# A change to a kernel

A Trainium2 kernel in raw Bass. Each change is traced through the code before it is run; then its result is given, and at the end why.

## The inputs

From the reference program:

~~~python
D_MODEL = 1024
BATCH = 1
SEQ = 1024
DEPTH = 2
DEC_BATCH = 1
DEC_SEQ = 64
PAST_LEN = 256
CHUNK = 64
Q_BLOCK = 128
N_EVEN = (DEPTH + 1) // 2
N_ODD = DEPTH // 2
HEAD_DIM = 64
H_A = 4
DK_A = HEAD_DIM
DV_A = 2 * HEAD_DIM
H_B = 8
DK_B = HEAD_DIM
H_C = D_MODEL // HEAD_DIM
C_PAST_CHUNKS = 8
C_BAND_PAST = C_PAST_CHUNKS * CHUNK
REL_CLIP = 256
D_FF = 4 * D_MODEL
NORM_EPS = 1e-6
A_QK = H_A * 2 * DK_A
A_V = H_A * DV_A
B_QK = H_B * DK_B
D_IN_EVEN = 2 * A_QK + A_V + 3 * B_QK + H_B
D_MIX = A_V + B_QK
NEG_INF = -1e30
kernel_name = 'hybrid_streaming_encoder_step'
_drawn_inputs = setup_inputs
def setup_inputs(seed: int = 0) -> dict:
    key = jax.random.key(seed)
    ks = jax.random.split(key, 32)
    def nrm(k, shape, scale=1.0):
        return scale * jax.random.normal(k, shape, jnp.float32)
    w_c = min(C_BAND_PAST, PAST_LEN)
    return {
        'x_prompt': nrm(ks[0], (BATCH, SEQ, D_MODEL)),
        'x_sample': nrm(ks[1], (DEC_BATCH, DEC_SEQ, D_MODEL)),
        'cache_a_k': nrm(ks[2], (N_EVEN, DEC_BATCH, PAST_LEN, H_A, 2 * DK_A)),
        'cache_a_v': nrm(ks[3], (N_EVEN, DEC_BATCH, PAST_LEN, H_A, DV_A)),
        'cache_b_k': nrm(ks[4], (N_EVEN, DEC_BATCH, PAST_LEN, H_B, DK_B)),
        'cache_b_v': nrm(ks[5], (N_EVEN, DEC_BATCH, PAST_LEN, H_B, DK_B)),
        'cache_b_logf': jax.nn.log_sigmoid(2.0 + nrm(ks[6], (N_EVEN, DEC_BATCH, PAST_LEN, H_B), 0.5)),
        'cache_c_k': nrm(ks[7], (N_ODD, DEC_BATCH, w_c, H_C, HEAD_DIM)),
        'cache_c_v': nrm(ks[8], (N_ODD, DEC_BATCH, w_c, H_C, HEAD_DIM)),
        'w_in_even': nrm(ks[9], (N_EVEN, D_MODEL, D_IN_EVEN), D_MODEL ** -0.5),
        'b_forget': 2.0 + nrm(ks[10], (N_EVEN, H_B), 0.1),
        'lam_q1': nrm(ks[11], (N_EVEN, DK_A), 0.1),
        'lam_k1': nrm(ks[12], (N_EVEN, DK_A), 0.1),
        'lam_q2': nrm(ks[13], (N_EVEN, DK_A), 0.1),
        'lam_k2': nrm(ks[14], (N_EVEN, DK_A), 0.1),
        'subln_g': 1.0 + nrm(ks[15], (N_EVEN, DV_A), 0.05),
        'w_out_even': nrm(ks[16], (N_EVEN, D_MIX, D_MODEL), D_MIX ** -0.5),
        'w_in_odd': nrm(ks[17], (N_ODD, D_MODEL, 3 * D_MODEL), D_MODEL ** -0.5),
        'rel_bias': nrm(ks[18], (N_ODD, H_C, 2 * REL_CLIP + 1), 0.5),
        'w_out_odd': nrm(ks[19], (N_ODD, D_MODEL, D_MODEL), D_MODEL ** -0.5),
        'g_pre_mix': 1.0 + nrm(ks[20], (DEPTH, D_MODEL), 0.05),
        'g_post_mix': 1.0 + nrm(ks[21], (DEPTH, D_MODEL), 0.05),
        'g_pre_ffn': 1.0 + nrm(ks[22], (DEPTH, D_MODEL), 0.05),
        'g_post_ffn': 1.0 + nrm(ks[23], (DEPTH, D_MODEL), 0.05),
        'w_ffn_up': nrm(ks[24], (DEPTH, D_MODEL, D_FF), D_MODEL ** -0.5),
        'w_ffn_down': nrm(ks[25], (DEPTH, D_FF, D_MODEL), D_FF ** -0.5),
    }
def setup_inputs(seed=0):
    import zlib
    import numpy as np
    out = dict(_drawn_inputs(seed))
    spreads = {}
    factors = {}
    for name, (base, spread) in spreads.items():
        noise = np.random.default_rng([zlib.crc32(name.encode()), seed]).standard_normal(out[name].shape)
        drawn = base * np.exp(spread * noise) if base else spread * noise
        out[name] = __import__('jax').numpy.asarray(drawn.astype(out[name].dtype))
    for name, factor in factors.items():
        out[name] = (out[name] * factor).astype(out[name].dtype)
    return out
~~~

## The kernel

This version passes the check below. Parts that the changes do not touch are left out, as marked.

~~~python
import concourse.bass as bass
from concourse import mybir
from contextlib import ExitStack, contextmanager
P = 128
D_MODEL, D_FF = 1024, 4096
KT_D = D_MODEL // P
N_PROMPT, N_SAMPLE, N_CACHE = 1024, 64, 256
TOK = N_PROMPT + N_SAMPLE
CHUNKS = [(0, 384), (384, 384), (768, 320)]
GROUPS = 8
FF_GROUPS = 8
KCOLS = N_PROMPT + N_CACHE + N_SAMPLE
QCOLS = TOK + 64
C_BAND = 640
SAMPLE = 8
# ... lines 16 to 40 left out
def block_of(kind, b):
    if b == SAMPLE:
        n = N_CACHE + N_SAMPLE
        return N_PROMPT, N_PROMPT, n, {"A": 1024 - 3 * P, "B": N_PROMPT, "C": C_BAND - 3 * P}[kind]
    n = P * (b + 1) if kind != "C" else min(C_BAND, P * (b + 1))
    k0 = P * (b + 1) - n
    return P * b, k0, n, {"A": 1024 - n, "B": k0, "C": C_BAND - n}[kind]
def banks_of(n):
    return -(-n // 512)
def key_tiles(kind, b):
    _, k0, n, _ = block_of(kind, b)
    first = SAMPLE if b == SAMPLE else k0 // P
    return [(o, min(P, n - o), first + o // P) for o in range(0, n, P)]
class Section:
    def __init__(self, kind, layer, reps, per, units=0, att="", g0=0, proj=False, f=0, last=False, nxt=0):
        self.kind, self.layer, self.reps, self.per = kind, layer, reps, per
        self.units = units
        self.att, self.g0, self.proj = att, g0, proj
        self.f, self.last, self.nxt = f, last, nxt
        self.base, self.unit, self.loaded = {}, 0, 0
# ... lines 61 to 63 left out
        return sum(len(slot) for slot in self.slots[:max(s, 0)])
# ... lines 65 to 77 left out
    def at(self, i, name, k=0):
        v = self.base.get(name, 0) + k
        return v if self.reps == 1 else i * self.per.get(name, 0) + v
# ... lines 81 to 93 left out
FROM_ONE = ("S", "ttr", "T", "tA", "tD", "pv", "oe", "oa", "ot", "ost")
def make_sections():
# ... lines 96 to 112 left out
    for layer in (0, 1):
# ... lines 114 to 130 left out
    base, unit, loaded = add(dict(whi=4, wlo=4), quad, {name: 1 for name in FROM_ONE}), 0, 4
    for s in out:
        s.base, s.unit, s.loaded = dict(base), unit, loaded
        unit += s.reps * s.units
        loaded += s.reps * s.per["wlo"]
        base = add(base, {name: v * s.reps for name, v in s.per.items()})
    assert base["wlo"] == unit == loaded
    return out, base, unit
SECTIONS, TOTALS, UNITS = make_sections()
def section(kind, layer, last=False):
    return next(s for s in SECTIONS if s.kind == kind and s.layer == layer and (not last or s.last))
NORMS = {0: dict(pre=("pre_mix", 0)), 1: dict(post=("post_mix", 0), pre=("pre_ffn", 0)),
         2: dict(post=("post_ffn", 0), pre=("pre_mix", 1)), 3: dict(post=("post_mix", 1), pre=("pre_ffn", 1)),
         4: dict(post=("post_ffn", 1))}
JOBS = [(n, c, part) for n in range(5)
        for c, part in (((0, "post"), (0, "pre"), (1, "post"), (2, "post"), (1, "pre"), (2, "pre")) if n % 2 else
                        ((0, "post"), (1, "post"), (2, "post"), (0, "pre"), (1, "pre"), (2, "pre"))) if part in NORMS[n]]
GAINS = [(which, layer) for which in ("pre_mix", "post_mix", "pre_ffn", "post_ffn") for layer in (0, 1)]
def nth_of(n, c, part):
    return [j for j in JOBS if j[2] == part].index((n, c, part))
AFTER_OUT = {
    "act": dict(post_rq=(-7.3, 1.3, 5.5), pre_hi0=(-5.75, 2.75, 7.4), pre_sq0=(-5.25, 3.25, 7.9), pre_hi1=(-4.8, 3.7, 8.4),
                pre_sq1=(-4.3, 4.2, 8.9), pre_rq=(-0.3, 8.3, 12.1)),
    "dve": dict(post_st=(-6.9, 1.5, 6.0), post_x0=(-6.75, 2.0, 6.4), post_x1=(-5.75, 2.75, 7.4), pre_lo0=(-4.75, 3.75, 8.4),
                pre_lo1=(-4.1, 4.95, 8.5), pre_red0=(-4.2, 6.05, 9.2), pre_red1=(-4.15, 6.1, 9.25), pre_st=(-0.05, 8.7, 12.6)),
    "pe": dict(post_stat=(-7.75, 0.75, 5.5), pre_stat=(-0.5, 8.25, 12.5)),
    "pool": dict(post_store=(-4.9, 3.6, 8)),
}
# ... lines 159 to 172 stand in the diff
    plan = AT_END if n == 4 else AFTER_OUT if n % 2 else AFTER_FF
    at = [(t, c, what) for what, ticks in plan[engine].items() for c, t in enumerate(ticks)]
    return [(c, what) for t, c, what in sorted(at) if start <= t < end]
SQUARES = {1: 2 * KT_D, 2: 3 * KT_D, 3: 2 * KT_D, 4: 3 * KT_D}
def squares_at(n, t=0):
    return sum(SQUARES[k] for k in range(1, n)) + t
# ... lines 179 to 182 left out
NORM_ON = 9
NORM_ON_FF = 5
OUT_TICK = 11
def build_program(nc, x_in, w_in, gains_in, subg_in, bf_in, lam_in, kcache, vcache, logf_cache, alibi, rel_bias,
                  ident_in, below_in, above_in, y_out, k_out, v_out, logf_out, vband_out):
# ... lines 188 to 190 left out
    with ctx:
# ... lines 192 to 204 left out
        ident, mean = own("ident", [P, P]), own("mean", [P, P])
# ... lines 206 to 213 left out
        stats = own("stats", [P, 14])
# ... lines 215 to 218 left out
        XRES, _ = place("XRES", r, [P, 8 * TOK])
        U, _ = place("U", r, [P, 8 * TOK], f32r)
        ACC, z = place("ACC", r + xb, [P, 8 * TOK])
        QT, z1 = place("QT", z, [P, TOK])
        KT, z1 = place("KT", z1, [P, KCOLS])
        VT, z1 = place("VT", z1, [P, TOK])
        TU, z2 = place("TU", z, [P, 2, 384])
        TS, _ = place("TS", z2, [P, 2, 384])
# ... lines 227 to 231 left out
        Qh, a = place("Qh", r, [P, QCOLS], f32r)
        Ql, a = place("Ql", a, [P, QCOLS], f32r)
        Kh, a = place("Kh", a, [P, KCOLS], f32r)
        Kl, a = place("Kl", a, [P, KCOLS], f32r)
# ... lines 236 to 243 left out
        ZF, _ = place("ZF", f0, [8, KCOLS])
        FA, _ = place("FA", f0 + KCOLS * 4, [8, KCOLS])
# ... lines 246 to 251 left out
        NC, _ = place("NC", f0 - KCOLS * 4, [8, KCOLS])
        RB0, _ = place("RB0", z + (TOK + KCOLS + 384) * 4, [16, 513])
        RB1, _ = place("RB1", z + (2 * TOK + KCOLS) * 4, [16, 768])
        x_scr = [nc.dram_tensor(f"x_scr{n}", (P, 8 * TOK), f32).ap() for n in range(3)]
        o_scr = nc.dram_tensor("o_scr", (GROUPS, P, TOK), f32).ap()
# ... lines 257 to 259 left out
        ps = ctx.enter_context(nc.psum_tensor("ps", [P, 8, 512], f32))
        def semaphore(name):
            return ctx.enter_context(nc.semaphore("s_" + name))
        names = ("D evA evD "
                 "ld0 ld1 ld2 whi wlo "
                 "qkhi qklo kc vc kst vst bias cm "
                 "S ttr ex ri sc cs comb "
                 "T tA tD pv oe "
                 "ms rs on2 ot oa "
                 "ost os0 os1 os2 os3 ohi olo o7h o7l "
                 "uhi um uu").split()
# ... lines 271 to 277 stand in the diff
            if not isinstance(value, int) or value > 0:
                eng.wait_ge(sem[name], value)
        @contextmanager
        def runs(eng, sec):
            if sec.reps == 1:
                yield None
# ... lines 284 to 286 left out
        def ct(buf, c, k, n=1):
            o, w = CHUNKS[c]
            return buf[:, 8 * o + k * w:8 * o + (k + n) * w]
        def gain(which, k):
            j = KT_D * GAINS.index(which) + k
            return G[:, j:j + 1]
        def norms_over(eng, first_attention):
            n = 0 if first_attention.layer == 0 else 2
            for name, each in (("hl", 2), ("ps", 1)):
                wait(eng, name, each * (nth_of(n, 2, "pre") + 1))
            eng.wait_ge(sem["rf"], JOBS.index((n, 2, "pre")) + 1)
            for c in range(3):
                wait(eng, f"xst{c}", 16 * n)
# ... lines 300 to 316 left out
        def _(sp):
            def load_unit(sec, i, k, u, prev):
                n = sec.pick(i, sec.loaded + k, sec.per["wlo"])
                wait(sp, "wlo", sec.pick(i, sec.loaded + k - prev + 1, sec.per["wlo"]))
# ... lines 321 to 342 left out
            for sec in SECTIONS:
                if sec.kind == "T0":
                    wait(sp, "uu", sec.at(None, "uu"))
                    sp.dma_start(KT[:, N_PROMPT:N_PROMPT + N_CACHE], kcache[GROUPS * sec.layer, :, :]).then_inc(sem["kc"], 16)
                    for u in range(3):
                        load_unit(sec, None, u, u, (1, 4, 4)[u] if sec.layer == 0 else 3)
                    if sec.layer == 0:
                        sp.wait_ge(sem["ps"], 3)
                        sp.dma_start(LF[:, N_PROMPT:N_PROMPT + N_CACHE], logf_cache).then_inc(sem["fl"], 16)
# ... lines 352 to 355 left out
                elif sec.kind == "ATT":
                    first = sec.g0 % GROUPS == 0
# ... lines 358 to 374 left out
                    def values(sec, i):
                        wait(sp, "pv", sec.at(i, "pv"))
                        sp.dma_start(V[:, 8:10, :], vcache[sec.g0 + i, :, :, :]).then_inc(sem["vc"], 16)
                    for i in range(sec.reps):
# ... lines 379 to 394 left out
                        wait(sp, "evD", sec.at(i, "evD"))
                        sp.wait_ge(sem["kc"], sec.at(i, "kc"))
                        sp.dma_start(k_out[g, :, :], KT[:, :]).then_inc(sem["kst"], 16)
                        sp.dma_start(v_out[g, :, :], VT[:, :]).then_inc(sem["vst"], 16)
                        if sec.proj:
                            for u in range(3):
                                load_unit(sec, i, u, u, 3)
                            sp.wait_ge(sem["qkhi"], sec.at(i, "qkhi", 2))
                            sp.wait_ge(sem["qklo"], sec.at(i, "qklo", 2))
                            sp.wait_ge(sem["kst"], sec.at(i, "kst", 16))
                            sp.dma_start(KT[:, N_PROMPT:N_PROMPT + N_CACHE], kcache[g + 1, :, :]).then_inc(sem["kc"], 16)
                            after = (sec, i + 1) if i + 1 < sec.reps else (SECTIONS[SECTIONS.index(sec) + 1], 0)
                            bias(*after)
                            if not after[0].proj:
                                sp.wait_ge(sem["D"], sec.at(i, "D", 7))
# ... lines 410 to 413 left out
                            sp.dma_start(o_scr[g % GROUPS, :, :], OT[:, :]).then_inc(sem["ost"], 16)
# ... lines 415 to 419 left out
                elif sec.kind == "OUT":
                    load_quad(sec, None, 0)
                    load_quad(sec, None, 4)
                else:
                    with runs(sp, sec) as i:
                        load_quad(sec, i, 0)
                        load_quad(sec, i, 4, sec.nxt)
            o, w = CHUNKS[2]
            for k in range(0, KT_D, 2):
# ... lines 429 to 434 stand in the diff
            sp.wait_ge(sem["fnc"], 16)
            sp.wait_ge(sem["toep"], 16)
            sp.wait_ge(sem["vb"], 16)
            for c in range(3):
                sp.wait_ge(sem[f"xst{c}"], 48 if c == 2 else 64)
        @block.gpsimd
        def _(pool):
            def lo_unit(sec, i, k, u):
                pool.wait_ge(sem["whi"], sec.pick(i, sec.loaded + k + 1, sec.per["wlo"]))
                pool.tensor_tensor(WL[u][:, :], WS[STAGE[u]][:, :], WH[u][:, :].bitcast(f32), ALU.subtract)\
                    .then_inc(sem["wlo"], 1)
            def norm(n, c, what):
                o, w = CHUNKS[c]
                cols = slice(8 * o, 8 * (o + w))
                if what == "post_load" and n in (2, 4):
                    pool.wait_ge(sem["D"], section("FF", n // 2 - 1, True).at(None, "D", 12 + (8 * (c + 1) if n == 2 else 0)))
                    pool.wait_ge(sem[f"xst{c}"], 16 * (n - 1))
                    dst = ct(XRES, c, 0, 8) if n == 2 else ct(XH, c, 0, 8).bitcast(f32)
                    pool.dma_start(dst, x_scr[n - 2][:, cols]).then_inc(sem[f"xl{c}"], 16)
                elif what == "post_a1":
# ... lines 455 to 463 stand in the diff
            def norm_at(n, tick):
                for c, what in norm_pieces("pool", n, tick, tick + 1):
                    norm(n, c, what)
            def sum_square(n, t):
                c, first = square_of(n, t)
                o, w = CHUNKS[c]
                pool.wait_ge(sem["sqo"], squares_at(n, t + 1))
                if first:
                    pool.tensor_copy(PSO[:, o:o + w], SQ[:, t % 2, 0:w]).then_inc(sem["sum"], 1)
                else:
                    pool.wait_ge(sem["sum"], squares_at(n, t))
                    pool.tensor_tensor(PSO[:, o:o + w], PSO[:, o:o + w], SQ[:, t % 2, 0:w], ALU.add).then_inc(sem["sum"], 1)
            pool.memset(mean[:, :], 0.5 / D_MODEL).then_inc(sem["ones"], 1)
# ... lines 477 to 479 left out
            pool.wait_ge(sem["ps"], 3)
            pool.memset(ZZ[:, :], 0.0).then_inc(sem["zz"], 1)
            for sec in SECTIONS:
# ... lines 483 to 485 left out
                elif sec.kind == "ATT":
                    if sec.g0 % GROUPS == 0:
                        norms_over(pool, sec)
                        pool.memset(Qh[:, TOK:QCOLS].bitcast(f32), 0.0).then_inc(sem["pad"], 1)
                        pool.memset(Ql[:, TOK:QCOLS].bitcast(f32), 0.0).then_inc(sem["pad"], 1)
                        if sec.layer == 0:
                            pool.wait_ge(sem["flogf"], 2)
                            pool.dma_start(logf_out[:, 0:N_PROMPT], LF[:, 0:N_PROMPT]).then_inc(sem["fst"], 16)
                            pool.dma_start(logf_out[:, N_PROMPT:TOK], LF[:, N_PROMPT + N_CACHE:]).then_inc(sem["fst"], 16)
                            pool.wait_ge(sem["fscan"], 2)
                            pool.dma_start(nc_scr, NC[:, :]).then_inc(sem["fnc"], 16)
                    with runs(pool, sec) as i:
# ... lines 498 to 506 left out
                        if sec.proj:
                            pool.wait_ge(sem["wlo"], sec.pick(i, sec.loaded + 2, sec.per["wlo"]))
# ... lines 509 to 525 left out
                elif sec.kind == "OUT":
                    n = 1 + 2 * sec.layer
                    for c, (t0, w) in enumerate(CHUNKS):
                        if c == 0:
                            pool.wait_ge(sem["S"], sec.at(None, "S"))
                        else:
                            pool.wait_ge(sem["D"], sec.at(None, "D", 1))
                        if n == 3:
                            pool.wait_ge(sem[f"xst{c}"], 32)
# ... lines 535 to 560 left out
        def _(act):
            def hi_unit(sec, i, k, u, uses, release):
                st = STAGE[u]
                act.wait_ge(sem[f"ld{st}"], sec.at(i, f"ld{st}", 16 * uses))
                wait(act, "D", release)
                act.copy(WH[u][:, :], WS[st][:, :]).then_inc(sem["whi"], 1)
            def norm(n, c, what):
                w = CHUNKS[c][1]
                h = int(what[-1]) if what[-1].isdigit() else 0
                if what.endswith("rq"):
                    j, cols = JOBS.index((n, c, what[:-3])), slice(CHUNKS[c][0], CHUNKS[c][0] + w)
                    act.wait_ge(sem["sta"], j + 1)
                    act.activation(RB[:, cols], ps[:, 6 + j % 2, 0:w], ACT.Abs_reciprocal_sqrt, bias=eps[:, 0:1], scale=2.0).then_inc(sem["zr"], 1)
                    act.wait_ge(sem["zr"], j + 1)
                    wait(act, "rf", j - 1)
                    act.activation(ZZH[:, j % 2, 0:w], RB[:, cols], ACT.Square).then_inc(sem["zs"], 1)
# ... lines 577 to 580 left out
                else:
                    act.wait_ge(sem["xu"], 2 * nth_of(n, c, "post") + h + 1)
                if what[:-1] == "pre_sq":
                    act.activation(ct(ACC, c, 4 * h, 4), ct(XRES, c, 4 * h, 4), ACT.Square).then_inc(sem["sqx"], 1)
                else:
                    for k in range(4 * h, 4 * h + 4):
                        ins = act.activation(ct(XH, c, k), ct(XRES, c, k), ACT.Copy, scale=gain(NORMS[n]["pre"], k))
                    ins.then_inc(sem["hh"], 1)
# ... lines 589 to 591 left out
            def square(n, t, src):
                wait(act, "sum", squares_at(n, t - 1))
                return act.activation(SQ[:, t % 2, 0:CHUNKS[square_of(n, t)[0]][1]], src, ACT.Square)
            first = Section("START", 0, 1, {})
# ... lines 596 to 605 left out
            act.copy(WH[0][:, 0:4 * P], WS[0][:, 0:4 * P]).then_inc(sem["wha"], 1)
# ... lines 607 to 609 left out
            ins.then_inc(sem["hh"], 1)
            act.copy(WH[0][:, 4 * P:], WS[0][:, 4 * P:]).then_inc(sem["whi"], 1)
            act.wait_ge(sem["xi0"], 16)
            for k in range(4, 8):
                ins = act.activation(ct(XH, 0, k), ct(XRES, 0, k), ACT.Copy, scale=gain(("pre_mix", 0), k))
                if k == 5:
                    ins.then_inc(sem["hm"], 1)
            ins.then_inc(sem["hh"], 1)
# ... lines 618 to 638 left out
            for sec in SECTIONS:
                if sec.kind == "T0":
                    if sec.layer == 0:
                        hi_unit(sec, None, 0, 0, 1, sec.at(None, "D", 9))
                        act.wait_ge(sem["lamdot"], 2)
                        act.activation(LP[:, :], LP[:, :], ACT.Exp).then_inc(sem["lamexp"], 1)
                        act.wait_ge(sem["fabs"], 1)
                        act.activation(FA[:, 0:TOK], FA[:, 0:TOK], ACT.Exp, scale=-1.0).then_inc(sem["fexp"], 1)
# ... lines 647 to 670 stand in the diff
                            (s, _), n = sec.spot(k), block_of(kind, sec.order[k])[2]
                            q, o = sec.score(k, m), P * sec.tile(k)
                            weights = PR[:, s % 2, m, o:o + n]
                            act.wait_ge(sem["ttr"], sec.at(i, "ttr", 2 * k + m + 1))
                            act.activation(weights, weights, ACT.Exp, bias=NM[:, q:q + 1], scale=-1.0, accum_out=L[:, q:q + 1])\
                                .then_inc(sem["ex"], 1)
                        def empty_turned(k):
# ... lines 678 to 681 left out
                            for dst, src in turned(kind, sec.order[k], sec.tile(k), 0):
                                ins = act.copy(dst, src)
# ... lines 684 to 691 left out
                        def output_hi(c, o):
                            n = 1 + c if c else o // 6
                            act.wait_ge(sem[f"os{n}"], sec.at(i, f"os{n}", 16))
                            act.copy(ct(XH, c, o), ct(XL, c, o).bitcast(f32)).then_inc(sem["ohi"], 1)
                        def last_output_hi(c):
                            t0, w = CHUNKS[c]
                            act.wait_ge(sem["oe"], sec.at(i, "oe", 3 * (c + 1)))
                            act.wait_ge(sem["D"], sec.at(i, "D"))
                            act.copy(ct(XH, c, 7), OT[:, t0:t0 + w]).then_inc(sem["o7h"], 1)
                        def empty_step(t):
                            act.wait_ge(sem["D"], sec.at(i, "D", t + 1))
                            if t == 0:
                                act.wait_ge(sem["qklo"], sec.at(i, "qklo", 2))
                                act.wait_ge(sem["kst"], sec.at(i, "kst", 16))
                                act.wait_ge(sem["vst"], sec.at(i, "vst", 16))
                            act.copy(oc0(t), ps[:, (0, 1, 7)[t % 3], 0:CHUNKS[0][1]]).then_inc(sem["evA"], 1)
# ... lines 708 to 718 left out
                        def values():
                            act.wait_ge(sem["T"], sec.at(i, "T", 1))
                            act.copy(V[0:N_SAMPLE, SAMPLE + 2, :], ps[0:N_SAMPLE, 1, 0:P])
                            act.copy(V[:, 0:4, :].rearrange("p t q -> p (t q)"), ps[:, 6, :]).then_inc(sem["tA"], 1)
                        for s in range(len(sec.slots) + 2):
# ... lines 724 to 741 left out
                            if sec.proj:
                                if s == len(sec.slots) - 1:
                                    act.wait_ge(sem["S"], sec.at(i, "S", 18))
                                    act.wait_ge(sem["evD"], sec.at(i, "evD", 3))
                                    act.copy(Qh[:, 0:TOK], QT[:, :]).then_inc(sem["qkhi"], 1)
# ... lines 747 to 749 left out
                                if s == len(sec.slots):
                                    act.wait_ge(sem["evD"], sec.at(i, "evD", 6))
                                    act.wait_ge(sem["kc"], sec.at(i, "kc", 16))
                                    act.copy(Kh[:, :], KT[:, :]).then_inc(sem["qkhi"], 1)
# ... lines 754 to 778 left out
                        act.wait_ge(sem["D"], sec.at(None, "D", t + 1))
                        square(1 + 2 * sec.layer, t, ps[:, (t + 2) % 6, 0:w]).then_inc(sem["sqo"], 1)
# ... lines 781 to 793 left out
                            act.wait_ge(sem["evD"], sec.at(i, "evD", t + 1))
# ... lines 795 to 803 left out
                                act.wait_ge(sem["sqo"], squares_at(2 + 2 * sec.layer, v + 1))
# ... lines 805 to 812 left out
                                act.wait_ge(sem["evD"], sec.at(i, "evD", 12 + v + 1))
                                square(2 + 2 * sec.layer, v, ct(ACC, c, v % 8)).then_inc(sem["sqo"], 1)
# ... lines 815 to 826 left out
        def _(dve):
# ... lines 828 to 830 left out
            def norm(n, c, what):
# ... lines 832 to 836 left out
                    dve.wait_ge(sem["sqx"], 2 * nth_of(n, c, "pre") + 2)
                    dve.tensor_tensor(ct(ACC, c, 0, 4), ct(ACC, c, 0, 4), ct(ACC, c, 4, 4), ALU.add).then_inc(sem["tr"], 1)
                elif step == "red1":
                    k = nth_of(n, c, "pre")
                    dve.wait_ge(sem["tr"], 2 * k + 1)
                    dve.tensor_tensor(ct(ACC, c, 0, 2), ct(ACC, c, 0, 2), ct(ACC, c, 2, 2), ALU.add).then_inc(sem["tr"], 1)
                    if k:
                        dve.wait_ge(sem["sta"], [m for m, job in enumerate(JOBS) if job[2] == "pre"][k - 1] + 1)
                    dve.wait_ge(sem["tr"], 2 * k + 2)
                    dve.tensor_tensor(PSX[:, 0:w], ct(ACC, c, 0), ct(ACC, c, 1), ALU.add).then_inc(sem["ps"], 1)
                elif step == "st":
                    dve.wait_ge(sem["zs"], j + 1)
                    bank = ps[:, 6 + j % 2, 0:w]
                    dve.scalar_tensor_tensor(out=bank, in0=bank, scalar=0.5 * EPS, in1=ZZH[:, j % 2, 0:w],
                                             op0=ALU.add, op1=ALU.mult).then_inc(sem["nu"], 1)
                    dve.wait_ge(sem["nu"], j + 1)
                    dve.scalar_tensor_tensor(out=bank if part == "post" else RB[:, cols], in0=bank, scalar=-1.5, in1=RB[:, cols],
                                             op0=ALU.add, op1=ALU.mult).then_inc(sem["rf"], 1)
                elif (n, c) == (4, 2) and step == "m0":
                    dve.wait_ge(sem["rf"], j + 1)
                    dve.wait_ge(sem["gn"], 48)
                    for k in range(0, 8, 2):
                        acc = ct(ACC, c, k, 2).rearrange("p (k w) -> p k w", k=2)
                        dve.tensor_tensor(acc, acc, factor(j, c, 2), ALU.mult).then_inc(sem["ym"], 1)
# ... lines 861 to 863 left out
                        dve.wait_ge(sem["ym"], k // 2 + 1)
                        dve.tensor_tensor(ct(ACC, c, k, 2), ct(XH, c, k, 2).bitcast(f32), ct(ACC, c, k, 2), ALU.subtract).then_inc(sem["ya"], 1)
                elif n == 4 and step in ("m0", "m1"):
                    h = int(step[1])
                    dve.wait_ge(sem["rf"], j + 1)
                    dve.wait_ge(sem["gn"], 24 + 8 * c + 4 * h + 4)
                    acc = ct(ACC, c, 4 * h, 4).rearrange("p (k w) -> p k w", k=4)
                    dve.tensor_tensor(acc, acc, factor(j, c, 4), ALU.mult).then_inc(sem["xs"], 1)
                elif n == 4 and step in ("a0", "a1"):
                    h, k0 = int(step[1]), nth_of(n, c, "post")
                    dve.wait_ge(sem["xs"], 2 * k0 + h + 1)
                    dve.wait_ge(sem[f"xl{c}"], 16 * n)
                    dve.tensor_tensor(ct(ACC, c, 4 * h, 4), ct(XH, c, 4 * h, 4).bitcast(f32), ct(ACC, c, 4 * h, 4), ALU.subtract).then_inc(sem["xu"], 1)
                elif step in ("x0", "x1"):
                    h, k0 = int(step[1]), nth_of(n, c, "post")
                    dve.wait_ge(sem["rf"], j + 1)
# ... lines 880 to 882 left out
                        dve.wait_ge(sem["gn"], 24 * (n // 2 - 1) + 8 * c + 4 * h + 4)
                    if n % 2 and c == 0:
                        for k in range(4 * h, 4 * h + 4):
                            ins = dve.scalar_tensor_tensor(out=ct(ACC, c, k), in0=oc0(k), scalar=gain(NORMS[n]["post"], k),
                                                           in1=ps[:, 6 + j % 2, 0:w], op0=ALU.mult, op1=ALU.mult)
# ... lines 888 to 890 left out
                    ins.then_inc(sem["xs"], 1)
                    dve.wait_ge(sem["xs"], 2 * k0 + h + 1)
                    dve.wait_ge(sem[f"xl{c}"], 16 * n)
                    dve.tensor_tensor(ct(XRES, c, 4 * h, 4), ct(XRES, c, 4 * h, 4), ct(ACC, c, 4 * h, 4), ALU.subtract).then_inc(sem["xu"], 1)
                elif step in ("lo", "lo0", "lo1"):
                    for h in range(2) if step == "lo" else (int(step[2]),):
                        dve.wait_ge(sem["hh"], 2 * nth_of(n, c, "pre") + h + 1)
# ... lines 898 to 900 left out
                        ins.then_inc(sem["hl"], 1)
# ... lines 902 to 906 left out
                dve.wait_ge(sem["sqo"], squares_at(n, 24))
                dve.tensor_tensor(PSX[:, 0:w], SQ[:, 0, 0:w], SQ[:, 1, 0:w], ALU.add).then_inc(sem["fin"], 1)
                dve.wait_ge(sem["fin"], n // 2)
                dve.wait_ge(sem["sum"], squares_at(n, 22))
                dve.tensor_tensor(PSO[:, o:o + w], PSO[:, o:o + w], PSX[:, 0:w], ALU.add).then_inc(sem["sum"], 2)
            def scaled(n, c):
                dve.wait_ge(sem["rf"], JOBS.index((n, c, "pre")) + 1)
# ... lines 914 to 917 left out
                                             op0=ALU.mult, op1=ALU.mult).then_inc(sem["evD"], 1)
                elif u == 1 and c < 2:
                    dve.scalar_tensor_tensor(out=KT[:, t0:t0 + w], in0=bank[:, 0:w], scalar=-1.0, in1=RB[:, t0:t0 + w],
                                             op0=ALU.mult, op1=ALU.mult).then_inc(sem["evD"], 1)
# ... lines 922 to 925 left out
                                             in1=RB[:, N_PROMPT:TOK], op0=ALU.mult, op1=ALU.mult).then_inc(sem["evD"], 1)
                else:
                    dve.scalar_tensor_tensor(out=VT[:, t0:t0 + w], in0=bank[:, 0:w], scalar=-1.0, in1=RB[:, t0:t0 + w],
                                             op0=ALU.mult, op1=ALU.mult).then_inc(sem["evD"], 1)
# ... lines 930 to 932 left out
            def low_weights(n, u):
                dve.wait_ge(sem["whi"], n + 1)
                wait(dve, "wlo", n)
                dve.tensor_tensor(WL[u][:, :], WS[STAGE[u]][:, :], WH[u][:, :].bitcast(f32), ALU.subtract).then_inc(sem["wlo"], 1)
# ... lines 937 to 939 left out
            def low_first(k0):
                dve.wait_ge(sem["hh" if k0 else "hq"], 1)
# ... lines 942 to 944 left out
                ins.then_inc(sem["hl" if k0 else "lq"], 1)
                half = slice(2 * k0 * P, 2 * k0 * P + 4 * P)
                dve.wait_ge(sem["whi" if k0 else "wha"], 1)
                dve.tensor_tensor(WL[0][:, half], WS[0][:, half], WH[0][:, half].bitcast(f32), ALU.subtract)\
                    .then_inc(sem["wlo" if k0 else "wla"], 1)
            low_first(0)
            low_first(2)
            for k in range(4, 8):
                if k == 4:
                    dve.wait_ge(sem["hm"], 1)
                elif k == 6:
                    dve.wait_ge(sem["hh"], 2)
                ins = dve.scalar_tensor_tensor(out=ct(XL, 0, k), in0=ct(XRES, 0, k), scalar=gain(("pre_mix", 0), k),
                                               in1=ct(XH, 0, k).bitcast(f32), op0=ALU.mult, op1=ALU.subtract)
                if k == 5:
                    ins.then_inc(sem["lm"], 1)
            ins.then_inc(sem["hl"], 1)
# ... lines 962 to 970 left out
            for sec in SECTIONS:
                if sec.kind == "T0" and sec.layer == 0:
                    def empty_start(s):
# ... lines 974 to 976 left out
                        dve.wait_ge(sem["D"], sec.at(None, "D", s + 1))
# ... lines 978 to 998 left out
                    dve.tensor_scalar(ZF[:, 0:TOK], ZF[:, 0:TOK], bF[:, 0:1], None, ALU.add).then_inc(sem["fz"], 1)
# ... lines 1000 to 1005 left out
                    dve.tensor_tensor(nlam[:, :], LP[:, 1:2], LP[:, 0:1], ALU.subtract).then_inc(sem["lam"], 1)
# ... lines 1007 to 1009 left out
                elif sec.kind == "T0":
                    def empty_next(*steps):
                        for s in steps:
                            dve.wait_ge(sem["D"], sec.at(None, "D", s + 1))
                            scaled(2, s // 3)
                            empty_qkv(s // 3, s % 3, ps[:, s % 6, :])
                    def pieces(c, what):
                        for step in what.split():
                            norm(2, c, step)
# ... lines 1019 to 1027 left out
                    pieces(2, "pre_st")
                    empty_next(6, 7)
                elif sec.kind == "ATT":
                    kind = sec.att
# ... lines 1032 to 1035 left out
                    def low_queries(n):
                        dve.wait_ge(sem["qkhi"], n)
                        dve.tensor_tensor(Ql[:, 0:TOK], QT[:, :], Qh[:, 0:TOK].bitcast(f32), ALU.subtract).then_inc(sem["qklo"], 1)
                    def low_keys(n):
                        dve.wait_ge(sem["qkhi"], n)
                        dve.tensor_tensor(Kl[:, :], KT[:, :], Kh[:, :].bitcast(f32), ALU.subtract).then_inc(sem["qklo"], 1)
                    if sec.g0 % GROUPS == 0:
# ... lines 1043 to 1050 stand in the diff
                            low_weights(sec.loaded - 3, 0)
                        if sec.layer == 0:
                            dve.wait_ge(sem["flog"], 1)
                            for t0, t1, to in ((0, N_PROMPT, 0), (N_PROMPT, TOK, N_PROMPT + N_CACHE)):
                                dve.scalar_tensor_tensor(out=LF[:, to:to + t1 - t0], in0=ZF[:, t0:t1], scalar=0.0, in1=FA[:, t0:t1],
                                                         op0=ALU.min, op1=ALU.subtract).then_inc(sem["flogf"], 1)
                            scan(N_PROMPT, KCOLS)
                            dve.wait_ge(sem["rels"], 16)
                    with runs(dve, sec) as i:
                        def scores(k, m):
                            _, _, n, b0 = block_of(kind, sec.order[k])
# ... lines 1062 to 1064 left out
                            dve.wait_ge(sem["S"], sec.at(i, "S", 2 * sec.bank_until(k) + m + 1))
# ... lines 1066 to 1114 left out
                        def empty_dense(t):
                            u, c = t // 3, t % 3
                            dve.wait_ge(sem["D"], sec.at(i, "D", t + 1))
                            if u == 0:
                                dve.wait_ge(sem["qkhi"], sec.at(i, "qkhi", 1))
                            elif u == 1:
                                dve.wait_ge(sem["qkhi"], sec.at(i, "qkhi", 2))
# ... lines 1122 to 1132 left out
                        def low_unit(u):
# ... lines 1134 to 1136 left out
                            dve.tensor_tensor(WL[u][:, :], WS[u][:, :], WH[u][:, :].bitcast(f32), ALU.subtract).then_inc(sem["wlo"], 1)
# ... lines 1138 to 1195 left out
                elif sec.kind == "OUT":
                    dve.wait_ge(sem["sq0"], 2 * (sec.layer + 1))
                    for k in (4, 2, 1):
                        wait(dve, "red", 3 * sec.layer + (0, 2, 1, 0, 0)[k])
                        out = ct(ACC, 0, 0, k) if k > 1 else PSO[:, 0:CHUNKS[0][1]]
                        dve.tensor_tensor(out, ct(ACC, 0, 0, k), ct(ACC, 0, k, k), ALU.add).then_inc(sem["red"], 1)
# ... lines 1202 to 1205 left out
                elif sec.kind == "FF":
                    with runs(dve, sec) as i:
                        for t in range(12):
                            c, u = t // 4, t % 4
                            w = CHUNKS[c][1]
                            dve.wait_ge(sem["D"], sec.at(i, "D", t + 1))
# ... lines 1212 to 1216 left out
                            dve.scalar_tensor_tensor(out=TU[:, t % 2, 0:w], in0=ps[:, t % 6, 0:w], scalar=0.0, in1=RB[:, o:o + w],
                                                     op0=ALU.max, op1=ALU.mult).then_inc(sem["evD"], 1)
                            dve.wait_ge(sem["evD"], sec.at(i, "evD", t + 1))
# ... lines 1220 to 1226 left out
                        def empty_down(*steps):
                            for v in steps:
                                dve.wait_ge(sem["D"], sec.at(i, "D", 12 + v + 1))
                                acc = ct(ACC, v // 8, v % 8)
                                bank = ps[:, v % 6, 0:CHUNKS[v // 8][1]]
                                if sec.f == 0:
                                    dve.tensor_copy(acc, bank).then_inc(sem["evD"], 1)
                                else:
                                    dve.wait_ge(sem["evD"], sec.at(i, "evD", v + 1 - 24))
                                    dve.tensor_tensor(acc, bank, acc, ALU.add).then_inc(sem["evD"], 1)
                        def pieces(c, what):
                            for step in what.split():
                                norm(2, c, step)
                        if (sec.last, sec.layer) == (True, 0):
                            empty_down(*range(10))
                            pieces(0, "post_st")
                            empty_down(10)
                            pieces(0, "post_x0")
                            empty_down(11, 12)
                            pieces(0, "post_x1")
                            empty_down(13, 14)
                            pieces(0, "pre_lo0")
# ... lines 1249 to 1260 stand in the diff
                            last_squares(2)
                            pieces(1, "pre_lo1")
                        else:
                            for t in range(12):
                                empty_down(2 * t, 2 * t + 1)
                                if sec.last:
# ... lines 1267 to 1269 left out
                    if sec.last and sec.layer == 1:
                        for tick in range(NORM_ON, LAST_TICK + 1):
                            norm_at(4, tick)
        @block.tensor
        def _(pe):
            def norm(n, c, what):
                part, step = what.split("_")
                w, j = CHUNKS[c][1], JOBS.index((n, c, part))
                if step == "stat":
                    if part == "post":
# ... lines 1280 to 1282 left out
                        else:
                            pe.wait_ge(sem["sum"], squares_at(n, (0, 12, 16)[c] if n % 2 else 8 * (c + 1)))
                    else:
                        src = PSX[:, 0:w]
                        pe.wait_ge(sem["ps"], nth_of(n, c, "pre") + 1)
                    if j >= 2 and JOBS[j - 2][2] == "post":
                        pe.wait_ge(sem["xs"], 2 * nth_of(*JOBS[j - 2]) + 2)
                    else:
                        wait(pe, "rf", j - 1)
                    pe.matmul(ps[:, 6 + j % 2, 0:w], mean[:, :], src, start=True, stop=True).then_inc(sem["sta"], 1)
            def norm_until(n, tick, since=0.25):
                for c, what in norm_pieces("pe", n, tick - since, tick):
                    norm(n, c, what)
# ... lines 1296 to 1300 left out
            def step(bank, c, slot, n=None, tick=None):
# ... lines 1302 to 1305 left out
                ins.then_inc(sem["D"], 1)
# ... lines 1307 to 1309 left out
            def h_ready(n, c):
                pe.wait_ge(sem["hl"], 2 * nth_of(n, c, "pre") + 2)
# ... lines 1312 to 1316 left out
            for sec in SECTIONS:
                if sec.kind == "T0":
                    if sec.layer == 0:
                        at = {(2, 12): 0, (6, 0): 1, (8, 0): 2}
                        for s in range(12):
# ... lines 1322 to 1324 left out
                            elif s >= 6:
                                pe.wait_ge(sem["evD"], 3 * ((s - 6) // 4) + (s - 6) % 4)
                            if c == 0 and s:
                                weights(sec, None, u)
                            for m in range(N_MM):
# ... lines 1330 to 1334 left out
                                elif (s, m) == (0, 6):
                                    pe.wait_ge(sem["hl"], 1)
                                elif (s, m) == (0, 12):
                                    weights(sec, None, u)
                                    pe.wait_ge(sem["lm"], 1)
                                elif (s, m) == (0, 18):
                                    pe.wait_ge(sem["hl"], 2)
                                elif u == 0 and m % 12 == 0:
                                    pe.wait_ge(sem["hl"], 2 * c + 1 + m // 12)
                                if (s, m) == (11, 0):
                                    pe.wait_ge(sem["rf"], 3)
                                ins = product(ps[:, s % 6 if s < 11 else 7, :], CHUNKS[c][1], c, u, 0, m, XH, KT_D, (XL, 0))
                            ins.then_inc(sem["D"], 1)
                    for s in range(9 if sec.layer == 1 else 0):
                        c, u = s // 3, s % 3
                        wait(pe, "evD", sec.at(None, "evD", s - 5))
                        if c == 0:
                            weights(sec, None, u)
                        if u == 0:
                            h_ready(2, c)
                        if s == 8:
                            norm_until(2, NORM_ON + 8, 0.25)
                            pe.wait_ge(sem["rf"], JOBS.index((2, 1, "pre")) + 1)
                        step(ps[:, s % 6 if s < 8 else 7, :], c, u, 2, NORM_ON + s)
                    if sec.layer == 1:
                        norm_until(2, NORM_ON + 8, 0.25)
                elif sec.kind == "ATT":
                    kind = sec.att
                    if sec.g0 % GROUPS == 0:
                        pe.wait_ge(sem["rf"], JOBS.index((2 * sec.layer, 2, "pre")) + 1)
                    with runs(pe, sec) as i:
                        def emptied(k):
                            wait(pe, "tA", sec.at(i, "tA", k))
                            wait(pe, "tD", sec.at(i, "tD", min(k, sec.per["tD"])))
                        def scores(s):
# ... lines 1370 to 1376 stand in the diff
                        def block_scores(k):
                            q0, k0, n, _ = block_of(kind, sec.order[k])
                            bank, at = 2 + sec.tile(k) // 4, sec.tile(k) % 4 * P
                            if sec.order[k] == SAMPLE:
                                pe.wait_ge(sem["pad"], 2 * (sec.layer + 1))
                            half = [slice(0, 64), slice(64, P)]
                            w = n // banks_of(n)
                            for b, o in enumerate(range(0, n, w)):
                                out = [ps[:, bank + 2 * m + b, at:512] for m in range(2)]
                                q, keys = slice(q0, q0 + P), slice(k0 + o, k0 + o + w)
                                for m in range(2):
                                    pe.matmul(out[m][:, 0:w], Qh[half[m], q], Kh[half[m], keys], start=True, stop=False)
# ... lines 1389 to 1400 left out
                                        ins.then_inc(sem["S"], 1)
                        def turn_values():
                            pe.wait_ge(sem["oe"], sec.at(i, "oe"))
                            pe.wait_ge(sem["oa"], sec.at(i, "oa"))
                            pe.wait_ge(sem["evD"], sec.at(i, "evD"))
                            for t in range(8):
                                pe.transpose(ps[:, 6 + t // 4, t % 4 * P:(t % 4 + 1) * P], VT[:, t * P:(t + 1) * P], ident[:, :])
                            pe.transpose(ps[0:N_SAMPLE, 1, 0:P], VT[:, N_PROMPT:TOK], ident[:, :]).then_inc(sem["T"], 1)
# ... lines 1409 to 1471 left out
                                        pe.wait_ge(sem["evD"], sec.at(i, "evD", {0: -2, 1: -1, 8: 0}.get(t, t - 1)))
# ... lines 1473 to 1479 left out
                                        pe.wait_ge(sem["evD"], sec.at(i, "evD"))
# ... lines 1481 to 1619 left out
~~~

## The check

Each version is built for the chip and then run in the instruction-level simulator with its race detector on. The run must end, and the outputs must be finite and agree with the reference within bounds. A version can fail by a data race, a semaphore race, a deadlock, NaN or inf, wrong values, a read of memory that it has not written, or a refusal by the build. The simulator fills memory that was never written with NaN and refuses most reads of bytes that still belong to an earlier tile. The race detector takes semaphore waits and drains, with what follows from them, as order. Queue order serves between TensorE's matmuls and transposes, except in the row-tile case below; on another engine it does not order a compute instruction's write after an earlier compute instruction's read, whatever the distance. It also counts as data races, when nothing orders them, two engines on one PSUM bank and 32-partition quadrant, reads included; two matmuls from different row tiles of one tiling mode into one bank and quadrant; and two Pool instructions in which different Q7 cores both read or both write the same 16 partitions, the cores being counted from each operand's start partition. A wait on an engine's compute instruction covers its earlier compute instructions. Most reads of SBUF or PSUM bytes last written under another tensor's name are refused, padding included.

## Change 1, to the kernel above

~~~diff
--- before.py
+++ after.py
@@ -159,14 +159,14 @@
 AFTER_FF = {
     "act": dict(post_rq=(0.5, 5.05, 10.0), pre_hi0=(2.5, 7.1, 12.5), pre_hi1=(3.5, 7.9, 12.6), pre_sq0=(6.5, 9.5, 12.7),
                 pre_sq1=(8.5, 10.5, 12.9), pre_rq=(12.8, 15.2, 16.2)),
-    "pe": dict(post_stat=(0.5, 5.75, 10.5), pre_stat=(13, 15.25, 16)),
+    "pe": dict(post_stat=(0.5, 5.75, 10.75), pre_stat=(13.25, 15.25, 16.8)),
     "pool": dict(post_load=(-1, 3.9, 7.9), post_store=(3.95, 8.5, 14)),
 }
 AT_END = {
     "act": dict(post_rq=(1.2, 5.05, 9.2)),
     "dve": dict(post_st=(1.7, 6.6, 9.05), post_m0=(1.75, 6.9, 9.75), post_a0=(1.8, 7.1), post_m1=(2.75, 8.1, 9.8), post_a1=(2.8,)),
     "pe": dict(post_stat=(0.75, 5.5, 8.75)),
-    "pool": dict(post_load=(-2.9, -2.8, -2.7), post_store=(3.6, 9.5), post_a1=(99, 9.3)),
+    "pool": dict(post_load=(-2.9, -2.8, -2.7), post_store=(3.6, 9.5), post_a1=(99, 9.3), post_half=(99, 7.9)),
 }
 LAST_TICK = 13
 def norm_pieces(engine, n, start, end):
@@ -271,7 +271,7 @@
         sem = {n: semaphore(n) for n in names}
         sem.update({n: semaphore(n) for n in (
             "x0q hq lq wha wla fin x0h xi0 xi1 xi2 evG zz sq0 red xl0 xl1 xl2 xst0 xst1 xst2 "
-            "sqo sum sqx tr ps sta zr zs nu rf gn ym ya yst xs xu hh hl hm lm").split()})
+            "sqo sum sqx tr ps sta zr zs nu rf gn ym ya yst xs xu hh hl hm lm qkp yh").split()})
         sem.update({n: semaphore(n) for n in "gain const pad ones fz fabs fexp flog fl flogf fscan fst fnc lamdot lamexp lam rbias rel rels toep vb".split()})
         block = ctx.enter_context(nc.Block())
         def wait(eng, name, value):
@@ -429,6 +429,7 @@
                 sp.wait_ge(sem["ya"], k // 2 + 1)
                 sp.dma_start(y_out[:, 8 * o + k * w:8 * o + (k + 2) * w], ct(ACC, 2, k, 2)).then_inc(sem["yst"], 16)
             sp.wait_ge(sem["yst"], 64)
+            sp.wait_ge(sem["yh"], 16)
             for name in ("kst", "vst", "ost"):
                 sp.wait_ge(sem[name], TOTALS[name])
             sp.wait_ge(sem["fst"], 32)
@@ -455,9 +456,14 @@
                     pool.wait_ge(sem["xs"], 2 * nth_of(n, c, "post") + 2)
                     pool.wait_ge(sem[f"xl{c}"], 16 * n)
                     pool.tensor_tensor(ct(ACC, c, 4, 4), ct(XH, c, 4, 4).bitcast(f32), ct(ACC, c, 4, 4), ALU.subtract).then_inc(sem["xu"], 1)
+                elif what == "post_half":
+                    pool.wait_ge(sem["xu"], 2 * nth_of(n, c, "post") + 1)
+                    pool.dma_start(y_out[:, 8 * o:8 * o + 4 * w], ct(ACC, c, 0, 4)).then_inc(sem["yh"], 16)
                 elif what == "post_store":
                     pool.wait_ge(sem["xu"], 2 * nth_of(n, c, "post") + 2)
-                    if n == 4:
+                    if (n, c) == (4, 1):
+                        pool.dma_start(y_out[:, 8 * o + 4 * w:8 * (o + w)], ct(ACC, c, 4, 4)).then_inc(sem[f"xst{c}"], 16)
+                    elif n == 4:
                         pool.dma_start(y_out[:, cols], ct(ACC, c, 0, 8)).then_inc(sem[f"xst{c}"], 16)
                     else:
                         pool.dma_start(x_scr[n - 1][:, cols], ct(XRES, c, 0, 8)).then_inc(sem[f"xst{c}"], 16)
@@ -647,24 +653,26 @@
                         act.wait_ge(sem["fexp"], 1)
                         act.activation(FA[:, 0:TOK], FA[:, 0:TOK], ACT.Ln, bias=1.0).then_inc(sem["flog"], 1)
                     for s in range(9 if sec.layer == 1 else 0):
-                        if s in (6, 7):
-                            hi_unit(sec, None, s - 6, s - 6, 1, sec.at(None, "D", s + 1))
+                        if s == 6:
+                            hi_unit(sec, None, 0, 0, 1, sec.at(None, "D", 7))
                         norm_at(2, NORM_ON + s)
-                        if s == 7:
-                            act.activation(stats[:, 13:14], mean[:, 0:1], ACT.Exp)
                 elif sec.kind == "ATT":
                     kind = sec.att
                     if sec.g0 % GROUPS == 0:
                         norms_over(act, sec)
                         act.wait_ge(sem["lam"], 1)
+                        before = SECTIONS[SECTIONS.index(sec) - 1]
+                        o = CHUNKS[2][0]
+                        act.wait_ge(sem["evD"], sec.base["evD"] - 4)
+                        act.copy(Qh[:, 0:o], QT[:, 0:o])
+                        act.copy(Kh[:, 0:o], KT[:, 0:o])
                         act.wait_ge(sem["evD"], sec.base["evD"] - 2)
-                        act.copy(Qh[:, 0:TOK], QT[:, :]).then_inc(sem["qkhi"], 1)
+                        act.copy(Qh[:, o:TOK], QT[:, o:TOK]).then_inc(sem["qkhi"], 1)
                         act.wait_ge(sem["evD"], sec.base["evD"] - 1)
                         act.wait_ge(sem["kc"], sec.base["kc"])
-                        before = SECTIONS[SECTIONS.index(sec) - 1]
-                        act.copy(Kh[:, :], KT[:, :]).then_inc(sem["qkhi"], 1)
-                        if sec.layer == 0:
-                            hi_unit(before, None, 1, 1, 1, before.at(None, "D", 10))
+                        act.copy(Kh[:, o:], KT[:, o:]).then_inc(sem["qkhi"], 1)
+                        act.activation(stats[:, 13:14], mean[:, 0:1], ACT.Exp)
+                        hi_unit(before, None, 1, 1, 1, before.at(None, "D", 8 if sec.layer else 10))
                         hi_unit(before, None, 2, 2, 1, before.at(None, "D", 9 if sec.layer else 11))
                     with runs(act, sec) as i:
                         def exps(k, m):
@@ -1043,8 +1051,18 @@
                         norms_over(dve, sec)
                         if sec.layer == 0:
                             dve.wait_ge(sem["lam"], 3)
-                        low_queries(sec.base.get("qkhi", 0) + 1)
-                        low_keys(sec.base.get("qkhi", 0) + 2)
+                        hi = sec.base.get("qkhi", 0)
+                        o, k0 = CHUNKS[2][0], block_of(sec.att, 7)[1]
+                        dve.wait_ge(sem["qkhi"], hi + 1)
+                        dve.tensor_tensor(Ql[:, o:TOK], QT[:, o:], Qh[:, o:TOK].bitcast(f32), ALU.subtract)
+                        dve.wait_ge(sem["qkhi"], hi + 2)
+                        dve.tensor_tensor(Kl[:, k0:N_PROMPT], KT[:, k0:N_PROMPT], Kh[:, k0:N_PROMPT].bitcast(f32), ALU.subtract)\
+                            .then_inc(sem["qkp"], 1)
+                        dve.tensor_tensor(Ql[:, 0:o], QT[:, 0:o], Qh[:, 0:o].bitcast(f32), ALU.subtract).then_inc(sem["qklo"], 1)
+                        if k0:
+                            dve.tensor_tensor(Kl[:, 0:k0], KT[:, 0:k0], Kh[:, 0:k0].bitcast(f32), ALU.subtract)
+                        dve.tensor_tensor(Kl[:, N_PROMPT:], KT[:, N_PROMPT:], Kh[:, N_PROMPT:].bitcast(f32), ALU.subtract)\
+                            .then_inc(sem["qklo"], 1)
                         dve.wait_ge(sem["D"], sec.base["D"])
                         empty_qkv(2, 2, ps[:, 7, :])
                         if sec.layer:
@@ -1249,12 +1267,11 @@
                             empty_down(15)
                             pieces(0, "pre_lo1")
                             empty_down(16, 17, 18, 19)
-                            pieces(1, "post_st")
                             low_weights(sec.loaded + 4, 0)
-                            pieces(1, "post_x0")
+                            pieces(1, "post_st post_x0")
                             empty_down(20, 21)
+                            low_weights(sec.loaded + 5, 1)
                             pieces(1, "post_x1")
-                            low_weights(sec.loaded + 5, 1)
                             empty_down(22, 23)
                             low_weights(sec.loaded + 6, 2)
                             pieces(1, "pre_lo0")
@@ -1370,7 +1387,10 @@
                             wait(pe, "ttr", sec.at(i, "ttr", 2 * sec.until(s)))
                             if s >= 2:
                                 emptied(1 + sec.until(s - 1))
-                            if s == 0:
+                            first = sec.g0 % GROUPS == 0
+                            if s == 0 and first:
+                                pe.wait_ge(sem["qkp"], sec.layer + 1)
+                            if s == int(first):
                                 pe.wait_ge(sem["qklo"], sec.at(i, "qklo", 2))
                             for k in sec.blocks(s):
                                 block_scores(k)
~~~

### Trace

1. Inventory, in diff order.
 - PE ticks in `AFTER_FF`: `post_stat` chunk 2 10.5→10.75; `pre_stat` 13/15.25/16→13.25/15.25/16.8. These place PE matmuls into banks 6 and 7 and increments of `sta`.
 - `AT_END` pool: new `post_half` for chunk 1 at 7.9.
 - New semaphores `qkp`, `yh`; SP waits `yh` 16.
 - Pool: `post_half` stores half of chunk 1 of y, and `post_store` (4,1) the rest.
 - ACT: T0 of layer 1 keeps only unit 0. Units 1 and 2 and the dummy Exp move after the Qh/Kh copies, which are split at column 768.
 - DVE: Ql/Kl made in pieces, with `qkp` then two `qklo`.
 - DVE, last FF of layer 0: `low_weights` 0 and 1 sit elsewhere among the pieces.
 - PE scores: slot 0 waits `qkp` in a first section, and `qklo` moves to slot 1.

2. Stores of y. `post_half` waits `xu` ≥ 2·nth+1. For n=4, c=1 the earlier `xu` increments are DVE's a0 and a1 of chunk 0 and a0 of chunk 1 (tick 7.1). The fourth is Pool's own `post_a1` at 9.3, issued later. The count therefore means that ACC tiles 0..3 of chunk 1 are final. The halves are columns 8·384..8·384+1536 and 8·384+1536..8·768, disjoint and complete. `xst1` still receives one 16 here, so its 64 stands. Chunk 0 of `post_half` has tick 99, outside every range. `sp.wait_ge(sem["yh"], 16)` closes it.

3. ACT copies. T0 empties run Q, K, V per chunk, nine `evD` in all. `base-4` is 5: Q0 K0 V0 Q1 K1, so QT and KT columns 0..767 are written. `base-2` is 7, which adds Q2. `base-1` is 8, which adds K2, and `kc` covers the cache columns. Qh and Kh lie over XRES. Is XRES still read at `base-4`? `norms_over(act, sec)` first waits `hl`, `ps`, `rf` and, in layer 1, all `xst`; DVE raised `hl` and `ps` after waiting for ACT's `hh` and `sqx`, so these waits cover ACT's own reads too. The `qkhi` increments sit on later ACT instructions, and a wait on these covers the earlier ones. This holds.

4. Moved weight units. Unit 1 overwrites WH[1] after `D` 8; the last use of u=1 is s=7, the eighth step. Unit 2 waits 9 and s=8 is the ninth. `whi` still rises in order 0, 1, 2. DVE's `low_weights(sec.loaded - 3, 0)` needs only unit 0, done at s=6. The Exp reads `mean`, written by Pool before any statistic matmul, and ACT has waited `rf` results of those. Nothing here forms a cycle.

5. DVE pieces. Kind A, block 7: n=1024, k0=0, so Kl[0:1024] precedes `qkp`. Kind C: n=640, k0=384, so Kl[384:1024] does. Ql[768:1088] covers queries 896..1023. The remaining pieces touch other columns, so PE may read at the same time. `qkp` rises once per layer, matching `sec.layer + 1`. That slot 0 holds block 7 alone lies in left-out lines. For C, two banks of 320 columns each leave no room for a three-tile block, and A fills all eight tiles.

6. Looping of the first section. `if s == int(first)` applies to every trip of `runs(pe, sec)`. If the first section has more than one repetition, trip 1 finds `qkp` already satisfied and reads the next group's Qh, Ql, Kh and Kl in slot 0 before `qklo` is waited for. The `ttr` wait concerns score banks of the previous trip, not these operands. `sec.reps` of that section is set in left-out lines. `after = (sec, i + 1) if i + 1 < sec.reps` shows that ATT sections can repeat, but not which one. This stays an open risk.

7. FF reorder on DVE. Unit 0's low part now comes before `post_st` of chunk 1 and unit 1's before `post_x1`. Each waits `whi` from ACT. ACT's hi units for this section are in left-out lines, so whether ACT first needs chunk 1's x0/x1 cannot be seen.

8. PE ticks. `norm_until(n, tick, since=0.25)` runs `norm_pieces("pe", n, tick - since, tick)`, which returns every piece with start ≤ t < end and keeps no record of what has run. In T0 of layer 1, `if s == 8: norm_until(2, NORM_ON + 8, 0.25)` uses the window [16.75, 17). After the loop, `if sec.layer == 1: norm_until(2, NORM_ON + 8, 0.25)` uses the same window again. With the old tick 16 both were empty. The new tick is 16.8, inside the window. For n=2 the plan is `AFTER_FF`, so both calls return (2, "pre_stat").

9. Does `norm` on PE filter a repeat? For this piece its printed `stat` branch waits `ps` ≥ nth+1 and `rf` ≥ j-1, then issues the matmul. JOBS has 3 entries for n=0, 6 for n=1 and 6 for n=2, so (2,2,"pre") is j=14 and the bank is 6+14%2=6. First call: `rf` ≥ 13, matmul into bank 6, `sta` becomes 15. Step 8 follows in bank 7. Second call: both waits are already met, so it issues another matmul into bank 6 and `sta` becomes 16.

10. Who uses bank 6 meanwhile? ACT's `pre_rq` waits `sta` ≥ 15 and reads `ps[:, 6, 0:320]`. DVE's `pre_st` then rewrites that bank in place (`nu`) and reads it again to make RB. Nothing between PE's first and second matmul waits for job 14's `zr`, `nu` or `rf`: the highest `rf` wait there is `JOBS.index((2, 1, "pre")) + 1` = 14, which is job 13. ACT's read and DVE's accesses are thus unordered with PE's second write to the same bank and quadrants. The Trainium skill's page on PSUM calls such a pair a collision, whatever the values. PE's `rf` ≥ 15 wait comes only at ATT, after the second call.

11. Further effect: `sta` is one too high from here on. ACT's wait for job 15 (`sta` ≥ 16) is already met before job 15's matmul, so the read of bank 7 for n=3 can come too early. That is a wait that the wrong increment meets, but it occurs later than the bank 6 conflict.

12. Could it hang first? Step 8's early statistic needs `ps` of chunk 2, from DVE, and `rf` 13. DVE's `pre_st` of chunk 2 precedes `empty_next(6, 7)`, and PE has by then issued steps 0..7 and needs `evD` 3 only. No cycle shows in the printed lines.

13. Weighing. The doubled `pre_stat` follows from printed lines alone and leaves PE's write of bank 6 unordered with ACT and DVE on every schedule. The extra `sta` count comes after it, and the loop question of step 6 would also be a data race. The forecast is a data race on PSUM bank 6 in T0 of layer 1.

Verdict before the run: it fails with a data race (chance of passing: 9 in 100).

### Result

The version failed with a data race.

~~~text
PsumBankConflict: PSUM bank conflict (core 0): PE WRITE(ps) and the earlier Activation READ(ps) both use PSUM bank 6, partitions 0-31, and nothing orders them: the earlier instruction is Activation instruction #742 and engine PE is only synchronized with Activation instructions through #741.
Prior Instruction I-2752 : ACT Activation wait:S[s_sta]>=15 out=[dt.float32@RB_67_set+768:[[1088, 128], [1, 320]]] in=[dt.float32@ps_set+3072:[[4096, 128], [1, 320]], dt.float32@small_69_set+3:[[12, 128], [1, 1]], 2, 0] func=ActivationFunctionType.Abs_reciprocal_sqrt  update:S[s_zr]++1
Current Instruction I-12967 :  PE Matmult wait:S[s_rf]>=13 out=[dt.float32@ps_set+3072:[[4096, 128], [1, 320]]] in=[dt.float32@PSX_82_set:[[384, 128], [1, 320]], dt.float32@mean_63_set:[[128, 128], [1, 128]]] start_tensor_calc=True stop_tensor_calc=True tile_size=(128, 128) tile_position=(0, 0)  update:S[s_sta]++1
~~~

## Trying a fix

Steps 8 to 10 of the trace found this fault. ACT #742 reads bank 6 after `s_sta` >= 15; the later PE matmul, waiting only `s_rf` >= 13, writes it again, being the repeated (2, 2, "pre") statistic placed by tick 16.8. A repair must issue each statistic once. Guarding PE's `norm` also covers the left-out body of `step`.

~~~diff
--- before.py
+++ after.py
@@ -1290,5 +1290,9 @@
         @block.tensor
         def _(pe):
+            placed = set()
             def norm(n, c, what):
+                if (n, c, what) in placed:
+                    return
+                placed.add((n, c, what))
                 part, step = what.split("_")
                 w, j = CHUNKS[c][1], JOBS.index((n, c, part))
~~~

The first window holding 16.8 issues job 14's matmul and later ones issue nothing, so `sta` is 15 there and counts from job 15 on are right again. The matmul comes no later than before, so it adds no wait that could close a cycle. Remaining risks are what the race hid: the split copies with `qkp` in layer 1, where the first section may repeat, and the `yh` store, which hangs if Pool never visits tick 7.9. Layer 0's attention ran without a report, which favours a pass. Chance of passing: 77 in 100.

The patched version passed the check.

The run confirms that issuing each PE statistic once removes the report, and no second fault showed; the patched version was not run on a chip. The guard cures the fault and gives up no part of the change. The call after the loop stays, without effect, and could be deleted. The cause's "waiting only `s_rf` >= 13" is not exact: `norm` also waits for `ps`. Whether `step` issues the same piece in its left-out body cannot be seen, so neither the call that issued the reported matmul nor the number of surplus `sta` increments is settled; the guard holds in either case.

## Why change 1 failed

The check and the message need an order between two engines on one PSUM bank and quadrant. Before the change both calls searched a window empty of PE pieces. The Trainium skill's PSUM page says that such overlapping accesses raise a collision and can return wrong data. On a chip the repeated matmul can also overwrite the bank around DVE's in-place update, and the surplus `sta` can start the next job's read early.

The trace in hindsight. Steps 8 to 10 decided it. Step 1 is false in one detail, which the heading of step 4 repeats: only unit 1 and the dummy Exp move. Unit 2's `hi_unit` line already stood after the Qh/Kh copies and is unchanged in the diff. This does not touch the fault. Step 5 on slot 0 rests partly on left-out lines. The open doubts of steps 6 and 7 are settled for the simulator only: the patched version keeps that DVE order and `if s == int(first)`, and it shows neither race nor deadlock. The second fault, in step 11, is absent from the patched version because the extra `sta` increment has gone; its early read was not run.

To carry over. When a tick in a schedule table is moved, list every call whose half-open window contains the new tick and confirm that the piece is issued once. A duplicate call that was harmless over an empty window then repeats both the bank write and the semaphore increment.
